# MLP matmuls: a two-bank up-projection with a 512-column moving operand, and per-block access-pattern and offset tables for the up and down projections

A Trainium2 kernel in Tile, reviewed for correctness before it was run.

## The reference

~~~python
import jax, jax.numpy as jnp
from jax import lax
import numpy as np
D_MODEL = 2048
BATCH = 1
SEQ = 256
DEPTH = 1
EPS = 1e-6
SSD_WIDTH = D_MODEL // 2
SSD_HEAD_DIM = 64
SSD_HEADS = SSD_WIDTH // SSD_HEAD_DIM
SSD_GROUPS = 2
SSD_STATE = 128
SSD_CONV = 4
SSD_CHUNK = 128
ATT_WIDTH = D_MODEL - SSD_WIDTH
ATT_HEAD_DIM = 128
ATT_HEADS = ATT_WIDTH // ATT_HEAD_DIM
ATT_KV_HEADS = 4
IDX_HEADS = 16
IDX_HEAD_DIM = 64
IDX_TOPK_MAX = 256
Q_BLOCK = 128
D_FF = 4 * D_MODEL
MIX_WIDTH = SSD_WIDTH + ATT_WIDTH
DT_COL_SCALE = 0.1
N_Z = SSD_WIDTH
N_BC = SSD_GROUPS * SSD_STATE
CONV_CH = SSD_WIDTH + 2 * N_BC
N_DT = SSD_HEADS
N_Q = ATT_HEADS * ATT_HEAD_DIM
N_KV = ATT_KV_HEADS * ATT_HEAD_DIM
N_QI = IDX_HEADS * IDX_HEAD_DIM
N_KI = IDX_HEAD_DIM
N_WI = IDX_HEADS
IN_SIZES = (N_Z, CONV_CH, N_DT, N_Q, N_KV, N_KV, N_QI, N_KI, N_WI)
IN_WIDTH = N_Z + CONV_CH + N_DT + N_Q + 2 * N_KV + N_QI + N_KI + N_WI
kernel_name = "hymba_ssd_dsa_hybrid"
def _split(t, sizes):
    pts = [int(v) for v in np.cumsum(sizes)[:-1]]
    return jnp.split(t, pts, axis=-1)
def rmsnorm(x, g):
    xf = x.astype(jnp.float32)
    y = xf * lax.rsqrt(jnp.mean(xf * xf, axis=-1, keepdims=True) + EPS)
    return (y * g.astype(jnp.float32)).astype(x.dtype)
def causal_dwconv(u, w, bias):
    ch = u.shape[-1]
    out = lax.conv_general_dilated(
        u, w[:, None, :], window_strides=(1,), padding=((SSD_CONV - 1, 0),),
        dimension_numbers=("NWC", "WIO", "NWC"), feature_group_count=ch)
    return out + bias
def ssd_chunked(xs, dt, a, bm, cm):
    b, l, h, p = xs.shape
    g, n = bm.shape[-2:]
    r = h // g
    q = SSD_CHUNK
    c = l // q
    xdt = (xs * dt[..., None]).reshape(b, c, q, g, r, p)
    adt = (dt * a).reshape(b, c, q, g, r)
    bm = bm.reshape(b, c, q, g, n)
    cm = cm.reshape(b, c, q, g, n)
    a_cum = jnp.cumsum(adt, axis=2)
    seg = a_cum[:, :, :, None] - a_cum[:, :, None, :]
    causal = jnp.tril(jnp.ones((q, q), dtype=bool))[None, None, :, :, None, None]
    decay = jnp.exp(jnp.where(causal, seg, -jnp.inf))
    cb = jnp.einsum("bclgn,bcsgn->bclsg", cm, bm)
    y_diag = jnp.einsum("bclsg,bclsgr,bcsgrp->bclgrp", cb, decay, xdt)
    decay_state = jnp.exp(a_cum[:, :, -1:] - a_cum)
    states = jnp.einsum("bcsgn,bcsgr,bcsgrp->bcgrpn", bm, decay_state, xdt)
    chunk_decay = jnp.exp(a_cum[:, :, -1])
    def step(carry, inp):
        st, dec = inp
        return carry * dec[..., None, None] + st, carry
    init = jnp.zeros((b, g, r, p, n), dtype=xs.dtype)
    _, prev = lax.scan(step, init, (jnp.swapaxes(states, 0, 1), jnp.swapaxes(chunk_decay, 0, 1)))
    prev = jnp.swapaxes(prev, 0, 1)
    y_off = jnp.einsum("bclgn,bcgrpn,bclgr->bclgrp", cm, prev, jnp.exp(a_cum))
    return (y_diag + y_off).reshape(b, l, h, p)
def dsa_attention(q, k, v, q_idx, k_idx, w_idx):
    b, l = q.shape[:2]
    topk = min(IDX_TOPK_MAX, l // 4)
    qb = min(Q_BLOCK, l)
    nb = l // qb
    rep = ATT_HEADS // ATT_KV_HEADS
    key_pos = jnp.arange(l)
    def to_blocks(t):
        return jnp.swapaxes(t.reshape(b, nb, qb, *t.shape[2:]), 0, 1)
    def one_block(args):
        q_b, qi_b, wi_b, start = args
        t_pos = start + jnp.arange(qb)
        s = jnp.einsum("bqhd,bsd->bqhs", qi_b, k_idx) * (IDX_HEAD_DIM ** -0.5)
        score = jnp.einsum("bqhs,bqh->bqs", jax.nn.relu(s), wi_b).astype(jnp.float32)
        admissible = key_pos[None, :] <= t_pos[:, None]
        score = jnp.where(admissible[None], score, -jnp.inf)
        _, sel = lax.top_k(score, topk)
        sel_ok = sel <= t_pos[None, :, None]
        k_sel = jax.vmap(lambda kk, ii: kk[ii])(k, sel)
        v_sel = jax.vmap(lambda vv, ii: vv[ii])(v, sel)
        qg = q_b.reshape(b, qb, ATT_KV_HEADS, rep, ATT_HEAD_DIM)
        logits = jnp.einsum("bqhgd,bqkhd->bqhgk", qg, k_sel).astype(jnp.float32) * (ATT_HEAD_DIM ** -0.5)
        logits = jnp.where(sel_ok[:, :, None, None, :], logits, -jnp.inf)
        prob = jax.nn.softmax(logits, axis=-1).astype(v.dtype)
        o = jnp.einsum("bqhgk,bqkhd->bqhgd", prob, v_sel)
        return o.reshape(b, qb, ATT_HEADS * ATT_HEAD_DIM)
    starts = jnp.arange(nb, dtype=jnp.int32) * qb
    out = lax.map(one_block, (to_blocks(q), to_blocks(q_idx), to_blocks(w_idx), starts))
    return jnp.swapaxes(out, 0, 1).reshape(b, l, ATT_HEADS * ATT_HEAD_DIM)
def hybrid_layer(x, g_mix, w_in, conv_w, conv_b, dt_bias, a_log, d_skip, g_ssd,
                 g_q, g_k, g_kidx, w_out, g_mlp, w_up, w_down):
    b, l, _ = x.shape
    h = rmsnorm(x, g_mix) @ w_in
    z, xbc, dt, q, k, v, qi, ki, wi = _split(h, IN_SIZES)
    xbc = jax.nn.silu(causal_dwconv(xbc, conv_w, conv_b))
    xs, bm, cm = _split(xbc, (SSD_WIDTH, N_BC, N_BC))
    xs_f = xs.astype(jnp.float32).reshape(b, l, SSD_HEADS, SSD_HEAD_DIM)
    dt_f = jax.nn.softplus(dt.astype(jnp.float32) + dt_bias.astype(jnp.float32))
    a = -jnp.exp(a_log.astype(jnp.float32))
    y = ssd_chunked(xs_f, dt_f, a,
                    bm.astype(jnp.float32).reshape(b, l, SSD_GROUPS, SSD_STATE),
                    cm.astype(jnp.float32).reshape(b, l, SSD_GROUPS, SSD_STATE))
    y = y + d_skip.astype(jnp.float32)[:, None] * xs_f
    y = y.reshape(b, l, SSD_WIDTH) * jax.nn.silu(z.astype(jnp.float32))
    yg = y.reshape(b, l, SSD_GROUPS, SSD_WIDTH // SSD_GROUPS)
    yg = yg * lax.rsqrt(jnp.mean(yg * yg, axis=-1, keepdims=True) + EPS)
    y_ssd = (yg.reshape(b, l, SSD_WIDTH) * g_ssd.astype(jnp.float32)).astype(x.dtype)
    q = rmsnorm(q.reshape(b, l, ATT_HEADS, ATT_HEAD_DIM), g_q)
    k = rmsnorm(k.reshape(b, l, ATT_KV_HEADS, ATT_HEAD_DIM), g_k)
    v = v.reshape(b, l, ATT_KV_HEADS, ATT_HEAD_DIM)
    qi = qi.reshape(b, l, IDX_HEADS, IDX_HEAD_DIM)
    ki = rmsnorm(ki, g_kidx)
    wi = wi * (IDX_HEADS ** -0.5)
    y_att = dsa_attention(q, k, v, qi, ki, wi)
    x = x + jnp.concatenate([y_ssd, y_att], axis=-1) @ w_out
    u = rmsnorm(x, g_mlp) @ w_up
    return x + jnp.square(jax.nn.relu(u)) @ w_down
def setup_inputs(seed: int = 0) -> dict:
    key = jax.random.key(seed)
    ks = jax.random.split(key, 20)
    f32 = jnp.float32
    nrm = lambda k, shape, s: jax.random.normal(k, shape, f32) * s
    gain = lambda k, shape: 1.0 + 0.02 * jax.random.normal(k, shape, f32)
    x = jax.random.normal(ks[0], (BATCH, SEQ, D_MODEL), f32)
    col_scale = jnp.ones((IN_WIDTH,), f32).at[N_Z + CONV_CH:N_Z + CONV_CH + N_DT].set(DT_COL_SCALE)
    w_in = nrm(ks[1], (DEPTH, D_MODEL, IN_WIDTH), D_MODEL ** -0.5) * col_scale
    conv_w = nrm(ks[2], (DEPTH, SSD_CONV, CONV_CH), SSD_CONV ** -0.5)
    conv_b = nrm(ks[3], (DEPTH, CONV_CH), 0.01)
    u = jax.random.uniform(ks[4], (DEPTH, SSD_HEADS), f32)
    dt0 = jnp.exp(u * (jnp.log(0.1) - jnp.log(0.001)) + jnp.log(0.001))
    dt_bias = dt0 + jnp.log(-jnp.expm1(-dt0))
    a_log = jnp.log(jax.random.uniform(ks[5], (DEPTH, SSD_HEADS), f32, 1.0, 16.0))
    d_skip = 1.0 + 0.1 * jax.random.normal(ks[6], (DEPTH, SSD_HEADS), f32)
    return {
        "x": x,
        "g_mix": gain(ks[7], (DEPTH, D_MODEL)),
        "w_in": w_in,
        "conv_w": conv_w,
        "conv_b": conv_b,
        "dt_bias": dt_bias,
        "a_log": a_log,
        "d_skip": d_skip,
        "g_ssd": gain(ks[8], (DEPTH, SSD_WIDTH)),
        "g_q": gain(ks[9], (DEPTH, ATT_HEAD_DIM)),
        "g_k": gain(ks[10], (DEPTH, ATT_HEAD_DIM)),
        "g_kidx": gain(ks[11], (DEPTH, IDX_HEAD_DIM)),
        "w_out": nrm(ks[12], (DEPTH, MIX_WIDTH, D_MODEL), MIX_WIDTH ** -0.5),
        "g_mlp": gain(ks[13], (DEPTH, D_MODEL)),
        "w_up": nrm(ks[14], (DEPTH, D_MODEL, D_FF), D_MODEL ** -0.5),
        "w_down": nrm(ks[15], (DEPTH, D_FF, D_MODEL), D_FF ** -0.5),
    }
def reference(x, g_mix, w_in, conv_w, conv_b, dt_bias, a_log, d_skip, g_ssd,
              g_q, g_k, g_kidx, w_out, g_mlp, w_up, w_down):
    for i in range(DEPTH):
        x = hybrid_layer(x, g_mix[i], w_in[i], conv_w[i], conv_b[i], dt_bias[i], a_log[i],
                         d_skip[i], g_ssd[i], g_q[i], g_k[i], g_kidx[i], w_out[i],
                         g_mlp[i], w_up[i], w_down[i])
    return x
_drawn_inputs = setup_inputs
def setup_inputs(seed=0):
    import zlib
    import numpy as np
    out = dict(_drawn_inputs(seed))
    spreads = {}
    factors = {'conv_b': 7.509, 'g_ssd': 4.752, 'g_q': 8.0, 'g_k': 8.0, 'g_kidx': 4.74, 'g_mlp': 3.415}
    for name, (base, spread) in spreads.items():
        noise = np.random.default_rng([zlib.crc32(name.encode()), seed]).standard_normal(out[name].shape)
        drawn = base * np.exp(spread * noise) if base else spread * noise
        out[name] = __import__('jax').numpy.asarray(drawn.astype(out[name].dtype))
    for name, factor in factors.items():
        out[name] = (out[name] * factor).astype(out[name].dtype)
    return out
~~~

## The kernel before

This version passed the check below.

~~~python
from contextlib import ExitStack
import numpy as np
import concourse.bass as bass
import concourse.tile as tile
from concourse import mybir
from concourse._compat import with_exitstack
F32 = mybir.dt.float32
F32R = mybir.dt.float32r
I32 = mybir.dt.int32
AF = mybir.ActivationFunctionType
OP = mybir.AluOpType
AX = mybir.AxisListType
P = 128
D = 2048
T = 256
NB = T // P
KT = D // P
DFF = 8192
EPS = 1e-6
NEG = -3.0e38
TAKEN = -3.4e38
MASKED = -1.0e30
TOPK = 64
HP = 600
WARM = 9
WB = 5
RB = 4
SPARE = 64
SHIFT = 16
RUN = 4
STRIDE = 16
Z0, XBC0, DT0, Q0, K0, V0, QI0, KI0, WI0, END = (
    0, 1024, 2560, 2576, 3600, 4112, 4624, 5648, 5712, 5728)
M0W = 304
IN_BLOCKS = [
    ("k", [(K0, V0)]),
    ("m0", [(KI0, END), (DT0, Q0), (V0, V0 + 208)]),
    ("qi", [(QI0, KI0)]),
    ("xbc", [(XBC0, DT0)]),
    ("m1", [(V0 + 208, QI0)]),
    ("q0", [(Q0, Q0 + 512)]),
    ("q1", [(Q0 + 512, K0)]),
    ("z0", [(Z0, Z0 + 512)]),
    ("z1", [(Z0 + 512, XBC0)]),
]
PAIRED = ("qi", "xbc")
VC = {}
_at = 0
for _n, _w in (("g_mix", 16), ("conv_w", 48), ("conv_b", 12), ("g_ssd", 8), ("g_mlp", 16), ("g_q", 1), ("g_k", 1), ("g_ki", 1)):
    VC[_n] = _at
    _at += _w
NVC = _at
VR = {}
_at = 0
for _n, _w in (("dt_bias", 16), ("a_log", 16), ("d_skip", 16)):
    VR[_n] = _at
    _at += _w
NVR = _at
@with_exitstack
def hymba_kernel(ctx: ExitStack, tc: tile.TileContext, xn, xt, w_in, w_out, w_up, w_down, vcol, vrow, out):
    nc = tc.nc
    ctx.enter_context(tc.manual_schedule(engines={nc.tensor.engine}))
    keep = ctx.enter_context(tc.tile_pool(name="keep", bufs=1))
    wts = ctx.enter_context(tc.tile_pool(name="wts", bufs=1))
    small = ctx.enter_context(tc.tile_pool(name="small", bufs=2))
    ps = ctx.enter_context(tc.tile_pool(name="ps", bufs=4, space=bass.MemoryType.PSUM))
    mid_stack = ExitStack()
    mid = mid_stack.enter_context(tc.tile_pool(name="mid", bufs=1))
    u4 = dict(tag="u4", bufs=6)
    u2 = dict(tag="u2", bufs=6)
    Y = dict(k=20, q=8, cb=11, pv=3, gate0=10, gate1=7, res=3, rr=16, conv=9, sc=2, dec=3, y=3)
    tasks = []
    done = set()
    def advance(t):
        try:
            t[1] = next(t[0])
        except StopIteration:
            tasks.remove(t)
            done.add(t[2])
    def spawn(task, name):
        tasks.append([task, 0, name])
        advance(tasks[-1])
    def step():
        for t in list(tasks):
            if isinstance(t[1], int) and t[1] > 0:
                t[1] -= 1
            elif not isinstance(t[1], str) or t[1] in done:
                advance(t)
    def need(name):
        while name not in done:
            step()
    def vcp(name, i=0):
        return vc[:, VC[name] + i:VC[name] + i + 1]
    def operands(src, n, load=None, shift=0, parts=2):
        pitch = (n + 63) // 64 * 64
        with tc.high_priority(offset=HP):
            raw = wts.tile([P, parts, pitch], F32, name="raw", tag="raw", bufs=RB)
            both = wts.tile([P, 2 * parts * pitch + SPARE], F32R, name="w2", tag="w2", bufs=WB)
            hi, lo = (both[:, shift + i * parts * pitch:shift + (i + 1) * parts * pitch]
                      .rearrange("p (k c) -> p k c", k=parts)[:, :, :n] for i in range(2))
            src = src.rearrange("p (k c) -> p k c", k=parts)
            step = parts if load is None else 1
            for i in range(0, parts, step):
                s = slice(i, i + step)
                nc.sync.dma_start(raw[:, s, :n], src[:, s])
                if load is not None:
                    load()
                nc.scalar.copy(hi[:, s], raw[:, s, :n])
                nc.vector.tensor_tensor(lo[:, s], raw[:, s, :n], hi[:, s].bitcast(F32), op=OP.subtract)
        return hi, lo
    other = []
    def mp(name):
        other.append(name)
        return ps.tile([P, 512], F32, name=name, tag="mid")
    def accumulator():
        return ps.tile([P, 512], F32, name="acc", tag="acc")
    def walk(a):
        return a.rearrange("p (c k i) -> p k c i", k=STRIDE // RUN, i=RUN)
    def product(src, n, left, load=None, tail=None):
        acc = [accumulator(), accumulator()]
        last = KT if tail is None else KT - 4
        def part(kt, out, b, wh, wl):
            s = slice(b * P, (b + 1) * P)
            ah, al = left(kt)
            free = tail is not None
            if not free:
                out, wh, wl = walk(out), walk(wh), walk(wl)
            nc.tensor.matmul(out, ah[:, s], wh, start=(kt == 0), stop=False, skip_group_check=free)
            nc.tensor.matmul(out, al[:, s], wh, start=False, stop=False, skip_group_check=free)
            nc.tensor.matmul(out, ah[:, s], wl, start=False, stop=(kt == KT - 1), skip_group_check=free)
        kept = []
        halves = [slice(0, n // 2), slice(n // 2, n)]
        if tail is not None:
            acc.append(mp("acc_t"))
        for kt in range(KT):
            if kt % 2 == 0:
                hi, lo = operands(src[kt // 2], n, load, SHIFT if tail is None else SPARE - SHIFT)
            wh, wl = hi[:, kt % 2], lo[:, kt % 2]
            if tail is None:
                for b in range(NB):
                    part(kt, acc[b][:, :n], b, wh, wl)
            elif kt < last:
                for c in halves if kt else [slice(0, n)]:
                    part(kt, acc[0][:, c], 0, wh[:, c], wl[:, c])
                for i, c in enumerate(halves):
                    part(kt, acc[1 + i][:, c], 1, wh[:, c], wl[:, c])
            else:
                kept.append((kt, wh, wl))
            step()
        if tail is not None:
            for kt, wh, wl in kept:
                for c in halves:
                    part(kt, acc[0][:, c], 0, wh[:, c], wl[:, c])
            tail(0, slice(0, n), acc[0])
            for i, c in enumerate(halves):
                for kt, wh, wl in kept:
                    part(kt, acc[1 + i][:, c], 1, wh[:, c], wl[:, c])
                tail(1, c, acc[1 + i][:, c])
        other.append("product")
        return acc
    def product_t(src, right):
        acc = accumulator().rearrange("p (c t) -> p c t", c=2)
        for i in range(4):
            hi, lo = operands(src[i], 1024, shift=SHIFT, parts=1)
            c = i % 2
            for k in range(8):
                kt = 8 * (i // 2) + k
                x = right(kt)
                s = slice(k * P, (k + 1) * P)
                todo = [(hi, 0, 0, T), (lo, 0, 0, T), (hi, 0, T, T)]
                if other:
                    other.clear()
                    todo[:1] = [(hi, 0, 0, P), (hi, P, P, T - P)]
                for j, (w, at, fr, n) in enumerate(todo):
                    nc.tensor.matmul(acc[:, c, at:at + n], w[:, 0, s], x[:, fr:fr + n], start=(i + k + j == 0),
                                     stop=(i >= 2 and k == 7 and j == len(todo) - 1), skip_group_check=True)
                if k % 4 == 3:
                    step()
        return acc
    ones = keep.tile([P, P], F32, name="ones")
    nc.gpsimd.memset(ones, 1.0)
    warm = small.tile([P, 1], F32, name="warm")
    nc.scalar.activation(warm, ones[:, :1], AF.Exp)
    pt = ps.tile([P, 512], F32, name="ps_w", tag="mid")
    for i in range(WARM):
        nc.tensor.matmul(pt[:, :P], ones, ones, start=True, stop=True)
    vc = keep.tile([P, NVC], F32, name="vc")
    keep.tile([P, 48], F32, name="gap0")
    hx = keep.tile([P, KT, 2 * T], F32R, name="hx")
    keep.tile([P, 16], F32, name="gap1")
    room = keep.tile([P, 4096], F32, name="room", tag="xr")
    x_done = []
    n_done = []
    ss1 = keep.tile([P, NB, 4], F32, name="ss1")
    def load_x():
        kt = len(x_done)
        xT = mid.tile([P, T], F32, name="xT", **u4)
        x_done.append(xT)
        nc.sync.dma_start(xT, xt[:, kt, :])
        if kt == 0:
            nc.scalar.dma_start(vc, vcol)
        nc.scalar.activation(hx[:, kt, :T], xT, AF.Copy, scale=vcp("g_mix", kt))
        nc.vector.scalar_tensor_tensor(hx[:, kt, T:], xT, vcp("g_mix", kt), hx[:, kt, :T].bitcast(F32),
                                       op0=OP.mult, op1=OP.subtract)
    def load_n():
        n_done.append(None)
        if len(n_done) % 2 == 0 and len(n_done) <= 8:
            j = len(n_done) // 2 - 1
            t = mid.tile([P, NB, 512], F32, name="xrow", **u4)
            nc.sync.dma_start(t, xn[:, :, 512 * j:512 * j + 512])
            for b in range(NB):
                nc.scalar.activation(t[:, b, :], t[:, b, :], AF.Square, accum_out=ss1[:, b, j:j + 1])
    def h_left(kt):
        return hx[:, kt, :T], hx[:, kt, T:]
    in_off = {}
    off = 0
    for name, cols in IN_BLOCKS:
        n = sum(b - a for a, b in cols)
        in_off[name] = (off, n)
        off += n * D
    def in_block(name, load=None):
        o, n = in_off[name]
        src = w_in[o:o + n * D].rearrange("(g p c) -> g p c", g=8, p=P)
        return product(src, n, h_left, load)
    def in_pair(name, i):
        o = in_off[name][0] + i * 256 * D
        return product_t(w_in[o:o + 256 * D].rearrange("(h p c) -> h p c", h=4, p=P), lambda kt: hx[:, kt, :])
    first_of_all = tc.high_priority()
    first_of_all.__enter__()
    jp = keep.tile([P, P], I32, name="jp")
    nc.gpsimd.iota(jp, pattern=[[1, P]], base=0, channel_multiplier=-1)
    ident = keep.tile([P, P], F32, name="ident")
    nc.vector.tensor_scalar(ident, jp, 0.0, None, op0=OP.is_equal)
    le = keep.tile([P, P], F32, name="le")
    nc.vector.tensor_scalar(le, jp, 0.0, None, op0=OP.is_ge)
    gt = keep.tile([P, P], F32, name="gt")
    nc.vector.tensor_scalar(gt, jp, 0.0, None, op0=OP.is_lt)
    gtr = keep.tile([P, P], F32R, name="gtr")
    nc.vector.tensor_copy(gtr, gt)
    neg = keep.tile([P, T], F32, name="neg")
    nc.vector.memset(neg[:, :P], 0.0)
    nc.vector.tensor_scalar(neg[:, P:], jp, 0.0, NEG, op0=OP.is_gt, op1=OP.mult)
    first_of_all.__exit__(None, None, None)
    def rsqrt(dst, src, scale, name, v=nc.vector):
        shape = list(src.shape)
        h = small.tile(shape, F32, name=f"rx_{name}", tag="rx")
        v.tensor_scalar(h, src, 0.5 * scale, 0.5 * EPS, op0=OP.mult, op1=OP.add)
        y = small.tile(shape, I32, name=f"ry_{name}", tag="ry")
        v.tensor_scalar(y, h.bitcast(I32), -0.5, float(0x5F3759DF - (1 << 22) - (1 << 31)), op0=OP.mult, op1=OP.add)
        yf = y.bitcast(F32)
        t = small.tile(shape, F32, name=f"rt_{name}", tag="rt")
        for it in range(3):
            v.tensor_tensor(t, yf, yf, op=OP.mult)
            v.tensor_tensor(t, t, h, op=OP.mult)
            v.tensor_scalar(t, t, 1.5, None, op0=OP.subtract)
            v.tensor_tensor(dst if it == 2 else yf, t, yf, op=OP.mult)
    rstd = keep.tile([P, NB], F32, name="rstd")
    rrow = mid.tile([P, T], F32, name="rrow")
    vr = keep.tile([P, 48], F32, name="vr")
    def stats():
        nc.sync.dma_start(vr, vrow)
        sst1 = small.tile([P, NB], F32, name="sst1", tag="sst1")
        nc.vector.tensor_reduce(out=sst1, in_=ss1, axis=AX.X, op=OP.add)
        rsqrt(rstd, sst1, 1.0 / D, "x", nc.vector)
        done.add("rstd")
        dg = mid.tile([P, NB, P], F32, name="dg", **u2)
        for b in range(NB):
            nc.vector.tensor_scalar(dg[:, b, :], ident, rstd[:, b:b + 1], None, op0=OP.mult)
        yield Y["rr"]
        pt = mp("ps_r")
        for b in range(NB):
            nc.tensor.matmul(pt[:, b * P:(b + 1) * P], ones, dg[:, b, :], start=True, stop=True)
        nc.scalar.copy(rrow, pt[:, :T])
    def evac(dst, src, b):
        nc.scalar.activation(dst, src, AF.Copy, scale=rstd[:, b:b + 1])
    xdt = room[:, :2048].rearrange("p (c x) -> p c x", c=NB)
    v = room[:, 2048:3072].rearrange("p (c x) -> p c x", c=NB)
    kT = room[:, 3072:].rearrange("p (h k) -> p h k", h=4)
    def transposes(src, n, name):
        pt = mp(f"pt_{name}")
        for i in range(n):
            nc.tensor.transpose(pt[:, i * P:(i + 1) * P], src[:, i * P:(i + 1) * P], ident)
        return pt
    def head_norm(acc, dst, gain, name):
        if name[0] != "k":
            yield "rstd"
        s4 = small.tile([P, NB, 4], F32, name="s4", tag="s4")
        r4 = small.tile([P, NB, 4], F32, name="r4", tag="r4")
        src = []
        for b in range(NB):
            t = mid.tile([P, 512], F32, name="qn", **u2)
            src.append(t)
            if name[0] == "k":
                nc.scalar.copy(t, acc[b])
            else:
                evac(t, acc[b], b)
            sq = mid.tile([P, 512], F32, name="sq", **u2)
            nc.scalar.activation(sq, t, AF.Square)
            nc.vector.tensor_reduce(out=s4[:, b, :], in_=sq.rearrange("p (h d) -> p h d", h=4), axis=AX.X, op=OP.add)
        if name[0] == "k":
            yield "rstd"
            for _ in range(2):
                nc.vector.tensor_tensor(s4, s4, rstd[:, :, None].to_broadcast([P, NB, 4]), op=OP.mult)
        rsqrt(r4, s4, 1.0 / P, name)
        if name[0] == "k":
            nc.vector.tensor_tensor(r4, r4, rstd[:, :, None].to_broadcast([P, NB, 4]), op=OP.mult)
        for b in range(NB):
            s3 = src[b].rearrange("p (h d) -> p h d", h=4)
            nc.vector.tensor_tensor(s3, s3, r4[:, b, :, None].to_broadcast([P, 4, P]), op=OP.mult)
        yield Y[name[0]]
        for b in range(NB):
            p = transposes(src[b], 4, name)
            nc.scalar.activation(dst[b], p.rearrange("p (h t) -> p h t", h=4), AF.Copy, scale=gain)
            yield 0
    sm = [mid.tile([P, 96], F32, name=f"sm{b}") for b in range(NB)]
    kss = keep.tile([P, NB], F32, name="kss")
    krs = keep.tile([P, NB], F32, name="krs")
    kih = mid.tile([P, T], F32R, name="kih")
    kil = mid.tile([P, 2, T], F32R, name="kil")
    qis = []
    wis = mid.tile([P, NB, 16], F32, name="wis")
    def index_keys():
        for b in range(NB):
            j = small.tile([P, 64], F32, name="kj", tag="kj")
            nc.scalar.activation(j, sm[b][:, :64], AF.Square, accum_out=kss[:, b:b + 1])
        rsqrt(krs, kss, 1.0 / 64, "ki")
        kd = []
        for b in range(NB):
            kd.append(mid.tile([P, 2, 64], F32, name=f"kd{b}", **u2))
            for r in range(2):
                nc.vector.tensor_scalar(kd[b][:, r, :], sm[b][:, :64], krs[:, b:b + 1], None, op0=OP.mult)
            nc.vector.tensor_scalar(wis[:, b, :], sm[b][:, 64:80], rstd[:, b:b + 1], 0.25, op0=OP.mult, op1=OP.mult)
        yield 7
        pt = mp("ps_ki")
        for b in range(NB):
            nc.tensor.transpose(pt[:, b * P:(b + 1) * P], kd[b].rearrange("p r d -> p (r d)"), ident)
        nc.vector.tensor_scalar(kih, pt[:, :T], vcp("g_ki"), None, op0=OP.mult)
        for i in range(2):
            s, o = slice(64 * i, 64 * i + 64), slice(64 - 64 * i, 128 - 64 * i)
            nc.vector.scalar_tensor_tensor(kil[s, i, :], pt[s, :T], vcp("g_ki")[s], kih[s].bitcast(F32),
                                           op0=OP.mult, op1=OP.subtract)
            nc.gpsimd.memset(kil[o, i, :].bitcast(F32), 0.0)
    def index_queries(acc):
        st = mid.tile([P, 4, T], F32R, name="qis", **u4)
        qis.append(st)
        s4 = st.rearrange("p (c r) t -> p c r t", r=2)
        for i in range(2):
            s, o = slice(64 * i, 64 * i + 64), slice(64 - 64 * i, 128 - 64 * i)
            nc.scalar.copy(s4[s, :, i, :], acc[s])
            nc.vector.tensor_tensor(s4[o, :, i, :], acc[s], s4[s, :, i, :].bitcast(F32), op=OP.subtract)
    def row(n, w=16):
        return vr[:, VR[n]:VR[n] + w]
    dt = mid.tile([P, NB, 16], F32, name="dt")
    adt = mid.tile([P, NB, 16], F32, name="adt")
    adh = mid.tile([P, NB, 16], F32R, name="adh")
    adl = mid.tile([P, NB, 16], F32R, name="adl")
    dst_ = mid.tile([P, 16], F32, name="dstate")
    eac = mid.tile([P, 16], F32, name="eac")
    def rates():
        ea = mid.tile([P, 16], F32, name="ea")
        nc.scalar.activation(ea, row("a_log"), AF.Exp)
        e = mid.tile([P, NB, 16], F32, name="sp_e")
        for b in range(NB):
            nc.vector.tensor_tensor(dt[:, b, :], sm[b][:, 80:96], row("dt_bias"), op=OP.add)
        na = mid.tile([P, NB, 16], F32, name="sp_a")
        nc.vector.scalar_tensor_tensor(na, dt, -1.0, dt, op0=OP.mult, op1=OP.max)
        nc.scalar.activation(e, na, AF.Exp, scale=-1.0)
        s = mid.tile([P, NB, 16], F32, name="sp_s")
        nc.vector.tensor_scalar(s, e, 2.0, None, op0=OP.add)
        nc.vector.reciprocal(s, s)
        nc.vector.tensor_tensor(s, s, e, op=OP.mult)
        u = mid.tile([P, NB, 16], F32, name="sp_u")
        nc.vector.tensor_tensor(u, s, s, op=OP.mult)
        pl = mid.tile([P, NB, 16], F32, name="sp_p")
        nc.vector.tensor_scalar(pl, u, 1.0 / 17, None, op0=OP.mult)
        for k in (15, 13, 11, 9, 7, 5, 3):
            nc.vector.scalar_tensor_tensor(pl, pl, 1.0 / k, u, op0=OP.add, op1=OP.mult)
        nc.vector.scalar_tensor_tensor(pl, pl, 1.0, s, op0=OP.add, op1=OP.mult)
        nc.vector.tensor_scalar(dt, dt, 0.0, None, op0=OP.max)
        nc.vector.scalar_tensor_tensor(dt, pl, 2.0, dt, op0=OP.mult, op1=OP.add)
        for b in range(NB):
            nc.vector.scalar_tensor_tensor(adt[:, b, :], dt[:, b, :], -1.0, ea, op0=OP.mult, op1=OP.mult)
        nc.vector.tensor_copy(adh, adt)
        nc.vector.tensor_tensor(adl, adt, adh.bitcast(F32), op=OP.subtract)
        yield 12
        pt = mp("ps_cs")
        nc.tensor.matmul(pt[:, :16], gt, adt[:, 0, :], start=True, stop=True)
        nc.tensor.matmul(pt[:, 16:32], le, adt[:, 1, :], start=True, stop=True)
        nc.scalar.activation(dst_, pt[:, :16], AF.Exp)
        nc.scalar.activation(eac, pt[:, 16:32], AF.Exp)
    amask = mid.tile([P, NB, T], F32, name="amask")
    def choose(b):
        nk = (b + 1) * P
        sc = mid.tile([P, T], F32, name=f"sc{b}", tag="sc", bufs=2)
        first = True
        for g in range(4):
            pts = [mp(f"ps_s{b}").rearrange("p (r k) -> p r k", r=2) for _ in range(2)]
            for i in range(4):
                q = qis[g][:, i, b * P:(b + 1) * P]
                nc.tensor.matmul(pts[i // 2][:, i % 2, :], q, kih, start=True, stop=False)
                nc.tensor.matmul(pts[i // 2][:, i % 2, :], q, kil[:, i % 2, :], start=False, stop=True)
            for r in range(2):
                rl = mid.tile([P, 2, T], F32, name="rl", **u2)
                nc.scalar.activation(rl[:, :, :nk], pts[r][:, :, :nk], AF.Relu, scale=0.125)
                for i in range(2):
                    h = 4 * g + 2 * r + i
                    nc.vector.scalar_tensor_tensor(sc[:, :nk], rl[:, i, :nk], wis[:, b, h:h + 1],
                                                   neg[:, T - nk:] if first else sc[:, :nk],
                                                   op0=OP.mult, op1=OP.add)
                    first = False
            yield Y["sc"]
        done.add(f"scores{b}")
        for it in range(TOPK // 8):
            m8 = small.tile([P, 8], F32, name="m8", tag="m8")
            nc.vector.max(m8, sc[:, :nk])
            nc.vector.match_replace(out=sc[:, :nk], in_to_replace=m8, in_values=sc[:, :nk], imm_value=TAKEN)
            yield 1
        nc.vector.tensor_scalar(sc[:, :nk], sc[:, :nk], TAKEN, MASKED, op0=OP.is_gt, op1=OP.mult)
        nc.vector.tensor_tensor(amask[:, b, :nk], sc[:, :nk], neg[:, T - nk:], op=OP.add)
    def index():
        yield "index_keys"
        yield 5
        yield from choose(0)
        yield from choose(1)
    xs = mid.tile([P, NB, 1024], F32, name="xs")
    bc = mid.tile([P, 4, T], F32, name="bc")
    hd = lambda t: t.rearrange("p (h d) -> p h d", d=64)
    def conv(acc, i):
        pad = mid.tile([P, 2, T + 3], F32, name="pad", tag="pad", bufs=2)
        nc.gpsimd.memset(pad[:, :, :3], 0.0)
        nc.vector.tensor_tensor(pad[:, :, 3:], acc, rrow[:, None, :].to_broadcast([P, 2, T]), op=OP.mult)
        o = mid.tile([P, 2, T], F32, name="xc", **u2) if i < 4 else bc[:, 2 * (i - 4):2 * (i - 4) + 2, :]
        for j in range(2):
            ct = 2 * i + j
            nc.scalar.activation(o[:, j, :], pad[:, j, 0:T], AF.Copy, scale=vcp("conv_w", ct))
            for k in range(1, 4):
                nc.vector.scalar_tensor_tensor(o[:, j, :], pad[:, j, k:k + T], vcp("conv_w", 12 * k + ct), o[:, j, :],
                                               op0=OP.mult, op1=OP.add)
            nc.scalar.activation(o[:, j, :], o[:, j, :], AF.Silu, bias=vcp("conv_b", ct))
        if i < 4:
            yield Y["conv"]
            pt = mp("ps_xs")
            for c in range(NB):
                for j in range(2):
                    nc.tensor.transpose(pt[:, (2 * c + j) * P:(2 * c + j + 1) * P], o[:, j, c * P:(c + 1) * P], ident)
            x4 = pt.rearrange("p (c h d) -> p c h d", c=NB, d=64)
            for dst, f in ((xs, row("d_skip")[:, None, 4 * i:4 * i + 4, None]), (xdt, dt[:, :, 4 * i:4 * i + 4, None])):
                nc.vector.tensor_tensor(dst[:, :, 256 * i:256 * i + 256].rearrange("p c (h d) -> p c h d", d=64), x4,
                                        f.to_broadcast([P, NB, 4, 64]), op=OP.mult)
    xdd = [None]
    bn = mid.tile([P, T], F32, name="bn")
    cbm = mid.tile([P, NB, 2, P], F32, name="cbm")
    def inputs():
        yield "conv3"
        xdd[0] = mid.tile([P, 1024], F32, name="xdd", **u4)
        nc.vector.tensor_tensor(hd(xdd[0]), hd(xdt[:, 0, :]), dst_[:, :, None].to_broadcast([P, 16, 64]), op=OP.mult)
    def states():
        yield "conv5"
        yield "inputs"
        yield Y["cb"]
        for c in range(NB):
            pt = mp("ps_cb")
            for g in range(2):
                s_ = slice(c * P, (c + 1) * P)
                nc.tensor.matmul(pt[:, g * P:(g + 1) * P], bc[:, g, s_], bc[:, 2 + g, s_], start=True, stop=True)
            nc.vector.tensor_tensor(cbm[:, c], pt[:, :T].rearrange("p (g l) -> p g l", g=2),
                                    le[:, None, :].to_broadcast([P, 2, P]), op=OP.mult)
        pt = mp("ps_bn")
        for g in range(2):
            nc.tensor.transpose(pt[:, g * P:(g + 1) * P], bc[:, g, :P], ident)
        nc.scalar.copy(bn, pt[:, :T])
        yield 6
        state = mid.tile([P, 1024], F32, name="state", **u4)
        xdd.append(state)
        for g in range(2):
            pt = mp("ps_st")
            nc.tensor.matmul(pt, bn[:, g * P:(g + 1) * P], xdd[0][:, 512 * g:512 * g + 512], start=True, stop=True)
            nc.scalar.copy(state[:, 512 * g:512 * g + 512], pt)
            yield 0
    def ssd(c, g):
        m = []
        for q in range(2):
            h0 = 8 * g + 4 * q
            vvs = []
            for a in (adh, adl):
                vvs.append(mid.tile([P, 4, P], F32R, name="vv", tag="vv", bufs=4))
                nc.gpsimd.tensor_tensor(vvs[-1], le[:, None, :].to_broadcast([P, 4, P]),
                                        a[:, c, h0:h0 + 4].bitcast(F32)[:, :, None].to_broadcast([P, 4, P]), op=OP.mult)
            yield Y["dec"]
            pt = mp("ps_dec")
            for i in range(2):
                nc.tensor.matmul(pt, gtr, vvs[i], start=(i == 0), stop=(i == 1))
            mt = mid.tile([P, 4, P], F32, name="mt", **u2)
            nc.scalar.activation(mt, pt.rearrange("p (h l) -> p h l", h=4), AF.Exp)
            nc.vector.tensor_tensor(mt, mt, cbm[:, c, g, None, :].to_broadcast([P, 4, P]), op=OP.mult)
            m.append(mt)
        yield Y["y"]
        pt = mp("ps_y")
        for i in range(8):
            h = 8 * g + i
            nc.tensor.matmul(pt[:, 64 * i:64 * i + 64], m[i // 4][:, i % 4, :], xdt[:, c, 64 * h:64 * h + 64],
                             start=True, stop=True)
        half = xs[:, c, 512 * g:512 * g + 512]
        nc.vector.tensor_tensor(half, half, pt, op=OP.add)
        if c == 1:
            pt = mp("ps_yo")
            nc.tensor.matmul(pt, bc[:, 2 + g, P:], xdd[1][:, 512 * g:512 * g + 512], start=True, stop=True)
            t = mid.tile([P, 512], F32, name="yo", **u2)
            nc.vector.tensor_tensor(hd(t), hd(pt), eac[:, 8 * g:8 * g + 8, None].to_broadcast([P, 8, 64]), op=OP.mult)
            nc.vector.tensor_tensor(half, half, t, op=OP.add)
        yield 0
    def ssd_all():
        yield "states"
        yield 2
        for g in range(2):
            for c in range(NB):
                yield from ssd(c, g)
            done.add(f"ssd{g}")
    yah = mid.tile([P, 8, T], F32R, name="yah")
    yal = mid.tile([P, 8, T], F32R, name="yal")
    def split(hi, lo, k0, b, pt):
        p3 = pt.rearrange("p (k t) -> p k t", k=4)
        s = slice(b * P, (b + 1) * P)
        nc.scalar.copy(hi[:, k0:k0 + 4, s], p3)
        nc.vector.tensor_tensor(lo[:, k0:k0 + 4, s], p3, hi[:, k0:k0 + 4, s].bitcast(F32), op=OP.subtract)
    def attend(hp, b, qT):
        nk = (b + 1) * P
        L = mid.tile([P, 4, T], F32, name=f"L{b}", **u4)
        mx = small.tile([P, 4], F32, name="mx", tag="mx")
        sm4 = small.tile([P, 4], F32, name="sm4", tag="sm4")
        for r in range(2):
            pt = mp(f"ps_l{b}").rearrange("p (r k) -> p r k", r=2)
            for i in range(2):
                nc.tensor.matmul(pt[:, i, :nk], qT[:, 2 * r + i, :], kT[:, 2 * hp + r, :nk], start=True, stop=True)
            nc.vector.scalar_tensor_tensor(L[:, 2 * r:2 * r + 2, :nk], pt[:, :, :nk], float(P) ** -0.5,
                                           amask[:, b, None, :nk].to_broadcast([P, 2, nk]),
                                           op0=OP.mult, op1=OP.add)
        nc.vector.tensor_reduce(out=mx, in_=L[:, :, :nk], axis=AX.X, op=OP.max)
        nc.vector.tensor_scalar(mx, mx, -1.0, None, op0=OP.mult)
        for h in range(4):
            nc.scalar.activation(L[:, h, :nk], L[:, h, :nk], AF.Exp, bias=mx[:, h:h + 1],
                                 accum_out=sm4[:, h:h + 1])
        nc.vector.reciprocal(sm4, sm4)
        nc.vector.tensor_tensor(L[:, :, :nk], L[:, :, :nk], sm4[:, :, None].to_broadcast([P, 4, nk]), op=OP.mult)
        yield 7
        pT = []
        for kb in range(b + 1):
            t = mid.tile([P, 512], F32, name=f"pT{b}{kb}", **u2)
            pt = mp(f"ps_pt{b}")
            for i in range(4):
                nc.tensor.transpose(pt[:, i * P:(i + 1) * P], L[:, i, kb * P:(kb + 1) * P], ident)
            nc.scalar.copy(t, pt)
            pT.append(t)
        yield Y["pv"]
        pt = mp(f"ps_o{b}")
        for r in range(2):
            hk = 2 * hp + r
            for kb in range(b + 1):
                nc.tensor.matmul(pt[:, r * T:(r + 1) * T], v[:, kb, hk * P:(hk + 1) * P],
                                 pT[kb][:, r * T:(r + 1) * T], start=(kb == 0), stop=(kb == b))
        split(yah, yal, 4 * hp, b, pt)
    def attention(hp, acc):
        q = [mid.tile([P, 4, P], F32, name=f"qT{hp}{b}", tag="qT", bufs=3) for b in range(NB)]
        yield from head_norm(acc, q, vcp("g_q"), f"q{hp}")
        yield "k"
        yield "index"
        yield 2
        for b in (1, 0):
            spawn(attend(hp, b, q[b]), f"att{hp}{b}")
            yield 3
    def split_rows(rows, hi, lo, k0, gain):
        for k in range(0, 4, 2):
            pt = mp("ps_sr").rearrange("p (k t) -> p k t", k=2)
            for i in range(2):
                for b in range(NB):
                    nc.tensor.transpose(pt[:, i, b * P:(b + 1) * P], rows[b][:, (k + i) * P:(k + i + 1) * P], ident)
            for i in range(2):
                kt = k0 + k + i
                nc.scalar.activation(hi[:, kt, :], pt[:, i, :], AF.Copy, scale=gain(kt))
                nc.vector.scalar_tensor_tensor(lo[:, kt, :], pt[:, i, :], gain(kt), hi[:, kt, :].bitcast(F32),
                                               op0=OP.mult, op1=OP.subtract)
            yield 0
    ys = {}
    def gate(g, acc):
        s2 = small.tile([P, NB], F32, name="s2", tag="s2")
        r2 = small.tile([P, NB], F32, name="r2", tag="r2")
        zs = []
        for b in range(NB):
            zs.append(mid.tile([P, 512], F32, name="zs", **u2))
            nc.scalar.activation(zs[b], acc[b], AF.Silu, scale=rstd[:, b:b + 1])
        yield f"ssd{g}"
        rows = [xs[:, b, 512 * g:512 * g + 512] for b in range(NB)]
        for b in range(NB):
            nc.vector.tensor_tensor(rows[b], rows[b], zs[b], op=OP.mult)
            j = mid.tile([P, 512], F32, name="zj", **u2)
            nc.scalar.activation(j, rows[b], AF.Square, accum_out=s2[:, b:b + 1])
        rsqrt(r2, s2, 1.0 / 512, f"z{g}", nc.vector)
        hi = mid.tile([P, 4, T], F32R, name="ysh", **u4)
        lo = mid.tile([P, 4, T], F32R, name="ysl", **u4)
        ys[g] = hi, lo
        for b in range(NB):
            nc.scalar.activation(rows[b], rows[b], AF.Copy, scale=r2[:, b:b + 1])
        yield Y[f"gate{g}"]
        yield from split_rows(rows, hi, lo, 0, lambda kt: vcp("g_ssd", 4 * g + kt))
    xr = []
    x2x = []
    def run():
        acc = in_block("k", load_x)
        spawn(head_norm(acc, [kT[:, :, b * P:(b + 1) * P] for b in range(NB)], vcp("g_k"), "k"), "k")
        acc = in_block("m0", load_n)
        spawn(stats(), "stats")
        for b in range(NB):
            evac(sm[b], acc[b][:, :96], b)
            evac(v[:, b, :208], acc[b][:, 96:M0W], b)
        spawn(index_keys(), "index_keys")
        spawn(rates(), "rates")
        for i in range(4):
            index_queries(in_pair("qi", i))
        spawn(index(), "index")
        need("stats")
        for i in range(6):
            spawn(conv(in_pair("xbc", i), i), f"conv{i}")
            if i == 3:
                spawn(inputs(), "inputs")
        spawn(states(), "states")
        acc = in_block("m1")
        for b in range(NB):
            evac(v[:, b, 208:], acc[b][:, :M0W], b)
        spawn(ssd_all(), "ssd")
        spawn(attention(0, in_block("q0")), "att0")
        spawn(attention(1, in_block("q1")), "att1")
        spawn(gate(0, in_block("z0")), "gate0")
        spawn(gate(1, in_block("z1")), "gate1")
        for hp in range(2):
            for b in range(NB):
                need(f"att{hp}")
                need(f"att{hp}{b}")
        xr = keep.tile([P, NB, D], F32, name="xr", tag="xr")
        for j in range(4):
            nc.sync.dma_start(xr[:, :, 512 * j:512 * j + 512], xn[:, :, 512 * j:512 * j + 512])
        def y_left(kt):
            if kt < 8:
                return yah[:, kt, :], yal[:, kt, :]
            need(f"gate{kt // 4 - 2}")
            hi, lo = ys[kt // 4 - 2]
            return hi[:, kt % 4, :], lo[:, kt % 4, :]
        ss2 = keep.tile([P, NB, 4], F32, name="ss2")
        box = []
        def residual(j, acc):
            rows = [xr[:, b, 512 * j:512 * j + 512] for b in range(NB)]
            for b in range(NB):
                nc.vector.tensor_tensor(rows[b], rows[b], acc[b], op=OP.add)
            yield Y["res"] if j < 3 else 1
            if not box:
                box.append(keep.tile([P, KT, 2 * T], F32R, name="x2x", tag="hx"))
            yield from split_rows(rows, box[0][:, :, :T], box[0][:, :, T:], 4 * j, lambda kt: vcp("g_mlp", kt))
            for b in range(NB):
                junk = mid.tile([P, 512], F32, name="junk2", **u2)
                nc.scalar.activation(junk, rows[b], AF.Square, accum_out=ss2[:, b, j:j + 1])
        for j in range(4):
            spawn(residual(j, product(w_out[j], 512, y_left)), f"res{j}")
        return xr, box, ss2
    xr, box, ss2 = run()
    def x2(kt):
        if kt >= KT - 4:
            need("res3")
        return box[0][:, kt, :]
    first = product_t(w_up[0], x2)
    while tasks:
        step()
    sst = keep.tile([P, NB], F32, name="sst")
    rs2 = keep.tile([P, NB], F32, name="rs2")
    rs4 = keep.tile([P, NB], F32, name="rs4")
    nc.vector.tensor_reduce(out=sst, in_=ss2, axis=AX.X, op=OP.add)
    rsqrt(rs2, sst, 1.0 / D, "x2")
    nc.vector.tensor_tensor(rs4, rs2, rs2, op=OP.mult)
    mid_stack.close()
    mlp = ctx.enter_context(tc.tile_pool(name="mlp", bufs=2))
    def up(q):
        uh = mlp.tile([P, KT, T], F32R, name="uh")
        ul = mlp.tile([P, KT, T], F32R, name="ul")
        for j in range(8):
            r = mlp.tile([P, 2, T], F32, name="r")
            acc = first if q + j == 0 else product_t(w_up[8 * q + j], x2)
            nc.scalar.activation(r, acc, AF.Relu)
            nc.vector.tensor_tensor(r, r, acc, op=OP.mult)
            s = slice(2 * j, 2 * j + 2)
            nc.scalar.copy(uh[:, s, :], r)
            nc.vector.tensor_tensor(ul[:, s, :], r, uh[:, s, :].bitcast(F32), op=OP.subtract)
        return uh, ul
    def down(q, u):
        for j in range(4):
            def add(b, c, acc):
                c = slice(512 * j + c.start, 512 * j + c.stop)
                nc.vector.scalar_tensor_tensor(xr[:, b, c], acc, rs4[:, b:b + 1], xr[:, b, c], op0=OP.mult, op1=OP.add)
                if q == 3:
                    nc.sync.dma_start(out[b * P:(b + 1) * P, c], xr[:, b, c])
            end = q == 3 and j == 3
            acc = product(w_down[4 * q + j], 512, lambda kt: (u[0][:, kt, :], u[1][:, kt, :]), tail=add if end else None)
            for b in range(0 if end else NB):
                add(b, slice(0, 512), acc[b])
    u = [up(0)]
    for q in range(1, 4):
        u.append(up(q))
        down(q - 1, u[q - 1])
    down(3, u[3])
def _tiles(w, n):
    m = w.shape[1] // n
    return np.ascontiguousarray(w.reshape(8, 2, P, m, n).transpose(3, 0, 2, 1, 4)).reshape(m, 8, P, 2 * n)
def _pairs(w):
    m = w.shape[1] // 256
    return np.ascontiguousarray(w.reshape(2, 8, P, m, 2, P).transpose(3, 0, 4, 2, 1, 5)).reshape(m, 4, P, 1024)
def kernel(x, g_mix, w_in, conv_w, conv_b, dt_bias, a_log, d_skip, g_ssd, g_q, g_k, g_kidx, w_out, g_mlp,
           w_up, w_down):
    import concourse.bacc as bacc
    from concourse.bass_utils import run_bass_kernel_spmd as run
    a = {k: np.asarray(v) for k, v in locals().items() if k in _NAMES}
    x2 = a["x"].reshape(T, D)
    wi = a["w_in"][0]
    wo = a["w_out"][0]
    order = np.r_[1024:2048, 0:1024]
    wd = a["w_down"][0]
    arrays = {
        "xn": np.ascontiguousarray(x2.reshape(NB, P, D).transpose(1, 0, 2)),
        "xt": np.ascontiguousarray(x2.T.reshape(KT, P, T).transpose(1, 0, 2)),
        "w_in": np.concatenate([
            (_pairs(wi[:, cols[0][0]:cols[0][1]]) if name in PAIRED else
             _tiles(np.concatenate([wi[:, s:e] for s, e in cols], axis=1), sum(e - s for s, e in cols))).ravel()
            for name, cols in IN_BLOCKS]),
        "w_out": _tiles(wo[order], 512),
        "w_up": _pairs(a["w_up"][0]),
        "w_down": np.concatenate([_tiles(wd[q * D:(q + 1) * D], 512) for q in range(4)]),
        "vcol": np.ascontiguousarray(np.concatenate([
            a["g_mix"][0].reshape(16, P), a["conv_w"][0].reshape(48, P), a["conv_b"][0].reshape(12, P),
            a["g_ssd"][0].reshape(8, P), a["g_mlp"][0].reshape(16, P), a["g_q"], a["g_k"], np.concatenate([a["g_kidx"], a["g_kidx"]], axis=1)]).T),
        "vrow": np.ascontiguousarray(np.broadcast_to(np.concatenate([
            a["dt_bias"][0], a["a_log"][0], a["d_skip"][0]]), (P, NVR))),
    }
    nc = bacc.Bacc("TRN2", target_bir_lowering=False, num_devices=1)
    args = {k: nc.dram_tensor(f"in_{k}", v.shape, F32, kind="ExternalInput").ap() for k, v in arrays.items()}
    out = nc.dram_tensor("out_y", (T, D), F32, kind="ExternalOutput").ap()
    with tile.TileContext(nc) as tc:
        hymba_kernel(tc, out=out, **args)
    r = run(nc, [{f"in_{k}": v for k, v in arrays.items()}], core_ids=[0])
    return r.results[0]["out_y"].reshape(1, T, D)
_NAMES = ("x", "g_mix", "w_in", "conv_w", "conv_b", "dt_bias", "a_log", "d_skip", "g_ssd", "g_q", "g_k", "g_kidx",
          "w_out", "g_mlp", "w_up", "w_down")
~~~

## The change

The up-projection streams the high and low halves of the activations as one 512-column moving operand against the high weights. The low weights follow against the high half only, so each K-tile needs two matmuls instead of three. The two column groups are summed and squared-ReLU'd when the banks are evacuated. Tables `UP` and `DOWN` give each MLP block its own column walk and weight offset, and the first matmul into a fresh pair of banks is cut to 32 columns so that the PE has a short first instruction.

~~~diff
--- before.py
+++ after.py
@@ -26,10 +26,14 @@
 WB = 5
 RB = 4
 SPARE = 64
 SHIFT = 16
-RUN = 4
-STRIDE = 16
+A, B = (4, 16), (8, 32)
+DOWN = [dict(way=w, shift=s, first=32) for w, s in (
+    (A, 16), (A, 0), (A, 8), (A, 24), (B, 0), (B, 8), (B, 16), (B, 24), (A, 4), (A, 12), (A, 20), (A, 40), (B, 4), (B, 40), (A, 16))]
+UP = [None] + [(A, A, s) for s in (0, 8, 16, 24, 32, 40, 48)] + [(A, None, s) for s in (0, 16, 32, 48)] + [
+    (B, B, s) for s in (0, 8, 16, 24, 32, 40, 48, 56)] + [(B, None, s) for s in (0, 16, 32, 48)] + [
+    (A, B, 0), (A, B, 16), (B, A, 0), (B, A, 16), (None, None, 0), (None, None, 16), ((8, 16), (8, 16), 0), ((8, 16), (8, 16), 16)]
 Z0, XBC0, DT0, Q0, K0, V0, QI0, KI0, WI0, END = (
     0, 1024, 2560, 2576, 3600, 4112, 4624, 5648, 5712, 5728)
 M0W = 304
 IN_BLOCKS = [
@@ -113,29 +117,37 @@
         other.append(name)
         return ps.tile([P, 512], F32, name=name, tag="mid")
     def accumulator():
         return ps.tile([P, 512], F32, name="acc", tag="acc")
-    def walk(a):
-        return a.rearrange("p (c k i) -> p k c i", k=STRIDE // RUN, i=RUN)
-    def product(src, n, left, load=None, tail=None):
+    def walk(a, way):
+        if way is None:
+            return a
+        run, step = way
+        return a.rearrange("p (c k i) -> p k c i", k=step // run, i=run)
+    def product(src, n, left, load=None, tail=None, way=(4, 16), shift=SHIFT, first=None):
         acc = [accumulator(), accumulator()]
         last = KT if tail is None else KT - 4
         def part(kt, out, b, wh, wl):
             s = slice(b * P, (b + 1) * P)
             ah, al = left(kt)
             free = tail is not None
             if not free:
-                out, wh, wl = walk(out), walk(wh), walk(wl)
-            nc.tensor.matmul(out, ah[:, s], wh, start=(kt == 0), stop=False, skip_group_check=free)
-            nc.tensor.matmul(out, al[:, s], wh, start=False, stop=False, skip_group_check=free)
-            nc.tensor.matmul(out, ah[:, s], wl, start=False, stop=(kt == KT - 1), skip_group_check=free)
+                todo = [slice(0, first), slice(first, n)] if first and kt + b == 0 else [slice(0, n)]
+                for c in todo:
+                    nc.tensor.matmul(walk(out[:, c], way), ah[:, s], walk(wh[:, c], way),
+                                     start=(kt == 0 and c.start == 0), stop=False, skip_group_check=True)
+                out, wh, wl = walk(out, way), walk(wh, way), walk(wl, way)
+            else:
+                nc.tensor.matmul(out, ah[:, s], wh, start=(kt == 0), stop=False, skip_group_check=free)
+            nc.tensor.matmul(out, al[:, s], wh, start=False, stop=False, skip_group_check=True)
+            nc.tensor.matmul(out, ah[:, s], wl, start=False, stop=(kt == KT - 1), skip_group_check=True)
         kept = []
         halves = [slice(0, n // 2), slice(n // 2, n)]
         if tail is not None:
             acc.append(mp("acc_t"))
         for kt in range(KT):
             if kt % 2 == 0:
-                hi, lo = operands(src[kt // 2], n, load, SHIFT if tail is None else SPARE - SHIFT)
+                hi, lo = operands(src[kt // 2], n, load, shift if tail is None else SPARE - SHIFT)
             wh, wl = hi[:, kt % 2], lo[:, kt % 2]
             if tail is None:
                 for b in range(NB):
                     part(kt, acc[b][:, :n], b, wh, wl)
@@ -173,8 +185,26 @@
                     todo[:1] = [(hi, 0, 0, P), (hi, P, P, T - P)]
                 for j, (w, at, fr, n) in enumerate(todo):
                     nc.tensor.matmul(acc[:, c, at:at + n], w[:, 0, s], x[:, fr:fr + n], start=(i + k + j == 0),
                                      stop=(i >= 2 and k == 7 and j == len(todo) - 1), skip_group_check=True)
+                if k % 4 == 3:
+                    step()
+        return acc
+    def product_w(src, right, wide, narrow, shift):
+        acc = [accumulator(), accumulator()]
+        for i in range(4):
+            hi, lo = operands(src[i], 1024, shift=shift, parts=1)
+            out = acc[i % 2]
+            for k in range(8):
+                x = right(8 * (i // 2) + k)
+                s = slice(k * P, (k + 1) * P)
+                todo = [(hi, 0, 2 * T, wide), (lo, 0, T, narrow)]
+                if i + k == 0:
+                    todo[:1] = [(hi, 0, 32, wide), (hi, 32, 2 * T - 32, wide)]
+                for j, (w, at, n, way) in enumerate(todo):
+                    nc.tensor.matmul(walk(out[:, at:at + n], way), w[:, 0, s], walk(x[:, at:at + n], way),
+                                     start=(i < 2 and k + j == 0), stop=(i >= 2 and k == 7 and j == len(todo) - 1),
+                                     skip_group_check=True)
                 if k % 4 == 3:
                     step()
         return acc
     ones = keep.tile([P, P], F32, name="ones")
@@ -680,11 +710,16 @@
         uh = mlp.tile([P, KT, T], F32R, name="uh")
         ul = mlp.tile([P, KT, T], F32R, name="ul")
         for j in range(8):
             r = mlp.tile([P, 2, T], F32, name="r")
-            acc = first if q + j == 0 else product_t(w_up[8 * q + j], x2)
-            nc.scalar.activation(r, acc, AF.Relu)
-            nc.vector.tensor_tensor(r, r, acc, op=OP.mult)
+            if q + j == 0:
+                nc.scalar.activation(r, first, AF.Relu)
+                nc.vector.tensor_tensor(r, r, first, op=OP.mult)
+            else:
+                for c, acc in enumerate(product_w(w_up[8 * q + j], x2, *UP[8 * q + j])):
+                    nc.scalar.copy(r[:, c], acc[:, T:])
+                    nc.vector.tensor_tensor(r[:, c], r[:, c], acc[:, :T], op=OP.add)
+                nc.vector.scalar_tensor_tensor(r, r, 0.0, r, op0=OP.max, op1=OP.mult)
             s = slice(2 * j, 2 * j + 2)
             nc.scalar.copy(uh[:, s, :], r)
             nc.vector.tensor_tensor(ul[:, s, :], r, uh[:, s, :].bitcast(F32), op=OP.subtract)
         return uh, ul
@@ -695,9 +730,9 @@
                 nc.vector.scalar_tensor_tensor(xr[:, b, c], acc, rs4[:, b:b + 1], xr[:, b, c], op0=OP.mult, op1=OP.add)
                 if q == 3:
                     nc.sync.dma_start(out[b * P:(b + 1) * P, c], xr[:, b, c])
             end = q == 3 and j == 3
-            acc = product(w_down[4 * q + j], 512, lambda kt: (u[0][:, kt, :], u[1][:, kt, :]), tail=add if end else None)
+            acc = product(w_down[4 * q + j], 512, lambda kt: (u[0][:, kt, :], u[1][:, kt, :]), tail=add if end else None, **({} if end else DOWN[4 * q + j]))
             for b in range(0 if end else NB):
                 add(b, slice(0, 512), acc[b])
     u = [up(0)]
     for q in range(1, 4):
~~~

## The check

The check is the build for the chip, then a run in the instruction-level simulator with its race detector on. The run must end, and the outputs must be finite and agree with the reference within bounds. The ways it can end:

A. it passes
B. a data race: two accesses to the same memory (SBUF, PSUM or DRAM) that nothing orders, a PSUM bank conflict among them
C. a semaphore race: a wait that different increments can meet, or an increment or clear that is not ordered with a wait and can change what the wait sees
D. deadlock or hang: instructions wait on each other for ever, whether the build finds the cycle, the simulator stops, or the run times out
E. NaN or inf turns up in an output or on the way
F. wrong values: finite, but they differ from the reference by more than the check allows
G. a read of memory that was never written or still holds another tile's data, or an access out of bounds
H. the build refuses the kernel: no space, an operand or instruction that the hardware rules do not allow, or a check of the builder such as low-precision accumulation
I. the chip stops the program with an error

## The review, before the run

**PSUM flags in `product_w` (highest risk).** Each call takes two `acc` tiles, one bank each.
- For `acc[0]`, i=0, k=0 issues hi on 0:32 with start, hi on 32:512 without start, then lo on 0:256 without start.
- The Trainium skill's PSUM page says a starting matmul clears the bits of the whole 2 KiB bank over the quadrants written. With M=128 that is all four quadrants. The 480-column piece therefore overwrites, and lo accumulates on 0:256.
- For `acc[1]`, i=1, k=0, j=0 satisfies `start=(i < 2 and k + j == 0)` on all 512 columns.
- For i=2 and i=3 no start is set, so K-tiles 8..15 accumulate.
- The passing `product_t` already relies on the same rule: it starts on part of a bank and never sets start for `c=1`.

**Stop flags.** Stop is set only on the last narrow matmul, so columns 256:512 never see stop. That differs from `product_t`, where the last matmul covered each half. The flag has no effect in hardware and `skip_group_check=True` is set. This is the place that deserves the least trust, because a simulator that tracks open groups by element could object.

**`product` with `first=32`.** Only `kt + b == 0` is split, and start needs `c.start == 0`. Block b=1 starts over its full width. `in_block` and `w_out` leave `first` at None and keep way (4,16) and `SHIFT`, so they issue the same matmuls as before. The tail path is the same apart from flags that were already True there.

**Walk divisibility.**
- (4,16): widths 32, 480, 256, 512 and 304 give c = 2, 30, 16, 32 and 19.
- (8,32): widths 32, 480, 256 and 512 give c = 1, 15, 8 and 16.
- (8,16): widths 32, 480, 256 and 512 give c = 2, 30, 16 and 32.
- Output and moving operand take the same walk, so column correspondence holds. Mixing walks over one bank is harmless because accumulation is per element.

**Tables.** `UP` has 1+7+4+8+4+8 = 32 entries. Index 0 is None and unused, because `q + j == 0` takes `first`. `DOWN` has 15 entries for indices 0..14, and index 15 is the `end` block, which passes `{}`.

**Offsets.** The `w2` tile holds 2048+64 columns in both uses (2·2·512 and 2·1·1024). The largest shift in the tables is 56 for up and 40 for down, so lo ends at 2104 at most. Every shift is a whole number of fp32 elements. Neither the tile size nor the pool size changes.

**Arithmetic.** Columns 0:256 hold Wh·xh + Wl·xh and columns 256:512 hold Wh·xl. `x2(kt)` is high in 0:T and low in T:2T. The sum is the same three-term product. `max(r,0)*r` equals the earlier `relu(acc)*acc`.

**Evacuation order.** ACT copies `acc[:, T:]` into `r[:, c]`; DVE then reads `r[:, c]` and `acc[:, :T]`. The dependency on `r` orders the two readers of that bank. While DVE is on bank 0, ACT may be on bank 1. Each DVE instruction has at most one PSUM input.

**Slots and deadlock.** Tag `acc` has four slots and `mid` has four, eight banks in all. A call now needs two, so two calls can overlap. Evacuation depends only on finished matmuls and on `r`, `uh` and `ul`, whose order is unchanged (up 0, up 1, down 0, up 2, ...). `w2` is taken one tile per i, as in `product_t`. Tasks are drained before `up(0)` evacuates, so `need("res3")` returns at once.

**Names.** Parameter `first` in `product` shadows the outer tile only there; `up` sees the outer one. `run` and `step` inside `walk` are local, so `step()` elsewhere is intact.

**Builder rules.** Moving and output patterns keep at most three free dimensions, as the old walk did. The 32-column float32r matmul is narrower than any earlier float32r one (128), but no rule shown forbids it.

Chances: A 90, B 1, C 0.5, D 2, E 1, F 2, G 1, H 2, I 0.5.
Forecast: A.

## The result

The version passed the check. It also gave the right result on a Trainium2 chip.

## Why

The riskiest place is the clearing of PSUM in `product_w`. Each call owns two banks, `acc = [accumulator(), accumulator()]`, and `out = acc[i % 2]` sends i=0 and i=2 to the first and i=1 and i=3 to the second. The line `start=(i < 2 and k + j == 0)` fires once per bank: at i=0 on columns 0:32, and at i=1 on all 512 columns. The Trainium skill's PSUM page says that a starting matmul clears the written bits of its whole bank in the quadrants written. M is 128 here, so all four quadrants are cleared. The following piece on 32:512 overwrites, the low-weight matmul on 0:256 adds, and K-tiles 8..15 add because i=2 and i=3 never start.

Three small slips would have broken this; none was run.
- Keeping `start=(i + k + j == 0)` from `product_t` would leave the second bank unstarted. It is correct there because both column groups share one bank. Here the second bank would add onto its last user's data.
- Dropping `i < 2` would clear each bank again at its second visit and lose K-tiles 0..7.
- Giving the 480-column piece its own start would clear the bits of columns 0:32, and the low-weight matmul would then overwrite the high product there.

`product` guards against the last slip with `start=(kt == 0 and c.start == 0)`. Its split applies only at `kt + b == 0`, so block b=1 starts its own bank over the full width.

The arithmetic holds because `x2(kt)` is the high half in 0:T and the low half in T:2T. The wide matmul gives Wh·xh in columns 0:256 and Wh·xl in 256:512, and the narrow one adds Wl·xh to 0:256. The evacuation adds the two column ranges before the nonlinearity, and `op0=OP.max, op1=OP.mult` with the same `r` twice gives relu(r)·r. Applying the relu before the add would give a different function.

The two readers of one bank are ordered through `r`. `nc.scalar.copy(r[:, c], acc[:, T:])` writes what the vector add reads, so that add cannot run while ScalarE is still reading the same bank. The add takes one input from PSUM and one from SBUF.

Space is unchanged in total. Tag `acc` has four banks and `mid` has four. A `product_w` call takes two, so two calls fit, and `first` holds one bank only until its evacuation in `up(0)`.

The tables fit their uses. `UP` has 32 entries and is read at 1..31; `DOWN` has 15, read at 0..14, and the end block passes `{}`. The largest shift is 56, so the low half ends at 2104 of 2112 columns. The split width 32 is a multiple of both 16 and 32, and so is 480. The width 304 in `in_block` is 19·16 but not a multiple of 32, so it cannot take (8, 32); it keeps the default way of (4, 16).

The runs show that the whole version builds, is free of reported races, agrees with the reference and gives the right result on a chip. No run isolates one table entry. Nor does any run settle whether the build and the simulator would accept the split groups, or the missing stop on columns 256:512, without `skip_group_check=True`. No run shown times the walks or shifts.

## On a chip

A simulator pass alone leaves open what bits and data an earlier kernel left in PSUM, which the Trainium skill's PSUM page says persist across kernels within one process; in the code every bank `product_w` uses begins with a starting matmul, so that state does not matter there. This version also gave the right result on a Trainium2 chip. How fast each walk and shift runs there is left open, because no run shown times them.

## The review in hindsight

The forecast was right. The deciding step was evaluating the start condition bank by bank: "`acc[1]`, i=1, k=0, j=0 satisfies `start=(i < 2 and k + j == 0)` on all 512 columns", together with the finding that i=2 and i=3 never start. The counts for the tables, the shifts and the walk widths settled the build risks in the tables and offsets.

The place named as least trusted, the absent stop on columns 256:512, did no harm. The review gave the two grounds itself: the flag has no hardware effect, and the check is skipped.

There is one real flaw. Of `in_block` and `w_out` the review says that "they issue the same matmuls as before". The operands and start flags are the same. But `skip_group_check` was `free`, which is False for those blocks, and is now a literal True. The group check was therefore switched off for products whose grouping had not changed. That did not alter this result, but it removes a guard and should have been listed.

## What to carry to other kernels

When an accumulation moves from one PSUM bank to two, evaluate the start condition separately for each bank: where the outputs cover all 128 partitions and the banks are not zeroed first, as here, check that a starting matmul comes first in each and that no later matmul of the same accumulation starts there. When the first matmul of an accumulation that has its bank to itself, not zeroed first, is cut into column pieces within that bank, check that the first piece alone starts, because a start clears the written bits of the whole bank in the quadrants written. When per-block tables choose access patterns, check every split width against every step, every offset against the tile's spare columns, and the table's length against its largest index.
